# A change to a kernel

A Trainium2 kernel in raw Bass. Each change is traced through the code before it is run; then its result is given, and at the end why.

## The inputs

From the reference program:

~~~python
D_MODEL = 1024
BATCH = 1
SEQ = 256
DEPTH = 1
GRID_W = 64
MEM_LEN = 256
HG_HEADS = 8
HG_DIM = 128
HG_WIDTH = HG_HEADS * HG_DIM
HG_CHUNK = 64
NA_HEADS = 8
NA_DIM = 64
NA_WIDTH = NA_HEADS * NA_DIM
NA_KH = 8
NA_KW = 16
CA_HEADS = 4
CA_DIM = 128
CA_WIDTH = CA_HEADS * CA_DIM
N_BRANCH = 3
D_FF = 2816
CONV_W = 3
EPS = 1e-6
F_FLOOR = 1e-12
MASK_NEG = -1e30
IN_SIZES = (HG_WIDTH,) * 5 + (NA_WIDTH,) * 3 + (CA_WIDTH,) + (D_MODEL,) * N_BRANCH
IN_COLS = sum(IN_SIZES)
DEPTH_2 = 2
N_MIXERS = 2
N_RWKV_LAYERS = (DEPTH_2 + 1) // 2
N_GMLP_LAYERS = DEPTH_2 // 2
N_MEM = 256
RWKV_HEAD = 64
RWKV_HEADS = D_MODEL // RWKV_HEAD
LORA_DECAY = 64
LORA_AAA = 64
LORA_GATE = 160
GN_EPS = 64e-5
GMLP_CHUNK = 128
GMLP_WIDTH = 2 * D_MODEL
GMLP_GROUP_DIM = 128
GMLP_GROUPS = GMLP_WIDTH // GMLP_GROUP_DIM
XATTN_HEADS = 4
XATTN_HEAD_DIM = D_MODEL // XATTN_HEADS
RMS_EPS = 1e-6
_drawn_inputs = setup_inputs
def setup_inputs(seed=0):
    out = dict(first_inputs(seed))
    for name, value in second_inputs(seed + 1).items():
        if name != "x":
            out[name + "_2"] = value
    return out
def setup_inputs(seed=0):
    import zlib
    import numpy as np
    out = dict(_drawn_inputs(seed))
    spreads = {}
    factors = {'norm_mix': 3.487,
     'hg_gnorm': 4.847,
     'na_rpb': 3.557,
     'mem_norm': 8.0,
     'conv_b': 5.129,
     'mem_norm_2': 6.436,
     'xattn_norm_2': 8.0,
     'rwkv_w1_2': 4.467,
     'rwkv_w2_2': 4.595,
     'rwkv_k_k_2': 3.447,
     'rwkv_ln_b_2': 8.0,
     'gmlp_v_norm_2': 6.969,
     'ffn2_norm_2': 3.661,
     'gmlp_b_s_2': 2.883}
    for name, (base, spread) in spreads.items():
        noise = np.random.default_rng([zlib.crc32(name.encode()), seed]).standard_normal(out[name].shape)
        drawn = base * np.exp(spread * noise) if base else spread * noise
        out[name] = __import__('jax').numpy.asarray(drawn.astype(out[name].dtype))
    for name, factor in factors.items():
        out[name] = (out[name] * factor).astype(out[name].dtype)
    return out
~~~

## The kernel

This version passes the check below. Parts that the changes do not touch are left out, as marked.

~~~python
from contextlib import ExitStack
import numpy as np
import concourse.bass as bass
from concourse import mybir
F32 = mybir.dt.float32
F32R = mybir.dt.float32r
I32 = mybir.dt.int32
ALU = mybir.AluOpType
ACT = mybir.ActivationFunctionType
AX = mybir.AxisListType.X
P = 128
D = 1024
KT = D // P
T = 256
TB = T // P
FF = 2816
FIT = FF // 256
FP = KT * T
HG_H, HG_D = 8, 128
NA_H, NA_D, NA_COLS, NA_WIN = 8, 64, 64, 16
CA_H, CA_D = 4, 128
XA_H, XA_D = 4, 256
RW_H, RW_D, CH = 16, 64, 64
NCH = T // CH
GM_W, GM_G = 2048, 16
# ... lines 26 to 29 left out
LEVELS = (32, 16, 8, 4, 2, 1)
# ... lines 31 to 36 left out
COL_EPS, COL_GN_EPS = 40, 41
PARAMS = [
# ... lines 39 to 44 left out
PCOL = {}
_at = 0
for _name, _n in PARAMS:
    PCOL[_name] = _at
# ... lines 49 to 58 stand in the diff
    ("mem_k", 2, 2), ("mem_v", 2, 2), ("w_in", 40, 40), ("na_o", 4, 2), ("ca_o", 4, 2), ("hg_o", 4, 4),
    ("w_out", 4, 4), ("ffn0", 22, 33), ("ffn1", 22, 33), ("rw_r", 4, 4), ("rw_k", 4, 4), ("rw_v", 4, 4),
    ("lora", 0, 3), ("rw_o", 4, 4), ("mem2_k", 4, 4), ("mem2_v", 4, 4), ("xq0", 4, 4), ("xo0", 4, 4),
# ... lines 62 to 64 left out
SEG, BLK = {}, {}
# ... lines 66 to 75 left out
NORM = {n: i for i, n in enumerate(
    ["mem", "mix0", "ffn0", "ffn1", "mix1", "mem2", "x0", "ffn2", "ffn3", "mix2", "x1", "ffn4", "fin2"])}
LATE = ("ffn0", "ffn1", "x0", "ffn2", "ffn3", "x1", "ffn4")
PLAIN = {n: i for i, n in enumerate(n for n in NORM if n not in LATE)}
SEM_NAMES = """
consts_in x_in mem_in mem2_in bias_in rows_in out_done piece_done high_done low_done op_high op_low u_evac
# ... lines 82 to 91 stand in the diff
    pass
class Link:
# ... lines 94 to 100 left out
        self.iv, self.start, self.per = i * per, self.n, per
# ... lines 102 to 104 left out
def build(nc, a):
    ctx = ExitStack()
    with ctx:
# ... lines 108 to 110 left out
        def both(name, pages=1):
            at = -(-nc.sbuf_base // 32) * 32
            plain = sb(name, [P, pages * FP])
# ... lines 114 to 118 left out
        t.sq, (t.sq_r,) = both("sq")
        t.work, (t.work_r,) = both("work")
# ... lines 121 to 123 left out
        t.pages, t.page_r = both("pages", N_PAGES)
        t.page = [t.pages[:, i * FP:(i + 1) * FP] for i in range(N_PAGES)]
        t.const = sb("const", [P, N_CONST])
# ... lines 127 to 130 left out
        t.pc = sb("pc", [P, KT * NCH])
        t.zrow = ctx.enter_context(nc.sbuf_tensor("zrow", [P, P], mybir.dt.bfloat16))
        t.ps = ctx.enter_context(nc.psum_tensor("ps", [P, 8, 512], F32))
# ... lines 134 to 148 left out
        @block.gpsimd
        def _(pool):
# ... lines 151 to 156 stand in the diff
def tiles(ap, n=KT):
    return ap.rearrange("p (n t) -> p n t", n=n)
def load_program(sp, a, t, s):
    def load(n, slot, first=False):
        if not first:
            sp.wait_ge(s["low_done"], n * 2 - 2)
        src = a.stream[n] if isinstance(n, int) else a.stream[bass.ds(n, 1)].rearrange("a p n -> p (a n)")
# ... lines 164 to 166 left out
    sp.dma_start(t.const[:], a.consts).then_inc(s["consts_in"], 16)
# ... lines 168 to 170 left out
    def bias(n):
        row, h = n // NA_H, n % NA_H
        part = slice(NA_COLS * (1 - row % 2), NA_COLS * (2 - row % 2))
# ... lines 174 to 186 left out
def tensor_program(pe, t, s):
    ps = t.ps
    def split_mm(out, w, act, start, stop, weights_move=False):
        for q, (x, y) in enumerate(((0, 0), (0, 1), (1, 0))):
            left, right = (act[y], w[x]) if weights_move else (w[x], act[y])
# ... lines 192 to 200 left out
    def up_block(n, bank, b, act, name=None):
        bank_free(n)
        for hf in range(2):
            w = piece(b, hf)
            for kk in range(4):
                k = 4 * hf + kk
                operand_part(name, k)
                for j in range(2):
                    cols = slice(kk * 256 + j * P, kk * 256 + (j + 1) * P)
# ... lines 210 to 213 left out
    def token_block(n, bank, b, act, name=None):
# ... lines 215 to 282 left out
        for bank in range(4, 8):
# ... lines 284 to 294 left out
        parts, hid = (piece(last, 0), piece(last, 1)), hidden_parts(t, 0)
# ... lines 296 to 303 left out
    def attention(g0, heads, q, k, v, kcs, dcs, dst_rows, bias=None):
# ... lines 305 to 368 left out
    for i, (level, hh) in enumerate(HG_STEPS):
# ... lines 370 to 392 left out
    for h in range(HG_H):
        for qb in range(TB):
            for b in range(TB):
                kept = (t.page[14] if b == qb else t.page[15])[:, (h * 2 + b) * P:(h * 2 + b + 1) * P]
# ... lines 397 to 417 left out
    for bank, i, w in ((4, 3, [[x[:, 0:P] for x in y] for y in first]),
                       (5, 4, [[x[:, 0:P] for x in y] for y in first]),
                       (6, 5, [[x[:, P:] for x in y] for y in first]),
                       (7, 5, [[x[:, k * P:(k + 1) * P] for k in range(KT)] for x in gate2])):
# ... lines 422 to 428 left out
    for which in range(3):
# ... lines 430 to 439 left out
        for j in range(KT):
            out = ps[:, 4 + j // 2, (j % 2) * T:(j % 2 + 1) * T]
            cols = slice(j * P, (j + 1) * P)
# ... lines 443 to 449 left out
        if which == 0:
            mm.then_inc(s["lora_mm"], 1)
        else:
            mm.then_inc(s["piece_done"], which)
    for q in range(4):
        if q == 0:
            pe.wait_ge(s["rw_bonus_in"], 1)
        pe.matmul(ps[:, q, :], cst(t, "head_ones"), t.work[:, q * 512:(q + 1) * 512],
                  start=True, stop=True).then_inc(s["rw_bonus_sum"], 1)
    for q in range(12):
        src = (t.page[9], t.page[5], t.page[6])[q // 4]
        b, c0 = q % 4 // 2, q % 2 * 4
        if q == 0:
            pe.wait_ge(s["lora_out"], 3)
            pe.wait_ge(s["rw_dec"], 1)
        if q >= 4:
            pe.wait_ge(s["rw_t_sb"], q - 3)
        for c in range(4):
            mm = pe.transpose(ps[:, 4 + q % 4, c * P:(c + 1) * P],
# ... lines 469 to 581 stand in the diff
    project("rw_o", (t.page_r[10], t.page_r[7]), first=2, n=2)
    mem_parts = (t.page_r[4], t.page_r[3])
# ... lines 584 to 662 left out
HG_STEPS = [(level, hh) for level in (64, *LEVELS, 128, "same") for hh in range(2)]
def hg_buf(t, i):
    buf = t.page[13] if i % 2 == 0 else t.page[6]
    return buf[:, 1024:2048], buf[:, 0:1024]
def att_buf(t, g):
# ... lines 668 to 694 stand in the diff
    rows = {
        "mem": (t.page[0], (s["mem_in"], 16, 0), ("mem_norm", 0), t.page[1]),
# ... lines 697 to 714 left out
def scalar_program(act, a, t, s):
    ps = t.ps
# ... lines 717 to 732 left out
    def operand_high(name, src, dst, ready, width=512):
# ... lines 734 to 737 left out
    def norm_squares(name, dst, halves=(0, 1)):
# ... lines 739 to 746 left out
    def log_root(dst, src, scale, col, var_read):
        f(dst, src, ACT.Ln, scale=scale, bias=t.stat[:, col:col + 1]).then_inc(s[var_read], 1)
# ... lines 749 to 756 left out
    def joint_root(name):
        log, inv, var, log2, std = fin_tiles(t)
# ... lines 759 to 762 left out
        f(inv, log, ACT.Exp, scale=-1.0).then_inc(s["fin_inv"], 1)
        f(std, log, ACT.Exp, scale=-0.5).then_inc(s["fin_std"], 1)
        act.wait_ge(s["norm_var"], NORM[name] + 1)
        f(log2, var, ACT.Ln, scale=1.0 / D, bias=eps).then_inc(s["fin_log2"], 1)
# ... lines 767 to 788 left out
    def take(n, bank, b, dst, func=ACT.Copy):
# ... lines 790 to 794 left out
    def take_run(seg, page, first=0, n=4, func=ACT.Copy):
# ... lines 796 to 812 left out
    def attention(g0, heads, scale, cols, dst, chores=()):
        def exp(g):
            buf, st = att_buf(t, g), (g % 2) * 8
# ... lines 816 to 818 left out
            for qb in range(TB):
                src = ps[:, 4 + g % 2, qb * 256:(qb + 1) * 256]
                ins = f(buf[:, qb * 256:(qb + 1) * 256], src, ACT.Exp, bias=t.stat[:, st + 2 + qb:st + 3 + qb],
                        scale=scale, accum_out=t.stat[:, st + 4 + qb:st + 5 + qb])
# ... lines 823 to 856 left out
        f(t.page[src], t.page[src], ACT.Sigmoid, scale=-1.0).then_inc(s["hg_sig"], 1)
# ... lines 858 to 870 left out
    for i, (level, hh) in enumerate(HG_STEPS):
# ... lines 872 to 935 left out
    def conv_middle(st, tile, k, half):
        act.wait_ge(s["u_evac"], st * 2 + (SEG["ffn0"] + half + 1))
        for j in (2 * half, 2 * half + 1):
            col = tile + (j % 2 + FF // P * (j // 2))
# ... lines 940 to 983 left out
    for which, name in ((0, "rwkv_w0_2"), (1, "rwkv_a0_2")):
        if which:
            act.wait_ge(s["piece_done"], 2 * BLK["lora"] + 4)
        else:
            act.wait_ge(s["lora_mm"], 1)
# ... lines 989 to 992 left out
        if which == 0:
            for q in range(4):
                c = slice(q * 512, (q + 1) * 512)
                act.wait_ge(s["rw_kk"], q + 1)
                f(t.page[15][:, c], t.page[1][:, c], ACT.Square).then_inc(s["rw_kk2"], 1)
    RATE = float(np.exp(-0.5))
    act.wait_ge(s["rw_cum"], 1)
    f(t.page[3], t.page[3], ACT.Exp, scale=-RATE).then_inc(s["rw_exp"], 1)
    f(t.page[4], t.page[2], ACT.Exp, scale=RATE).then_inc(s["rw_exp"], 1)
    f(t.page[10], t.page[2], ACT.Exp, scale=-RATE).then_inc(s["rw_exp"], 1)
    for q in range(4):
        act.wait_ge(s["rw_kkfloor"], q + 1)
        f(t.h[:, q * 512:(q + 1) * 512], t.h[:, q * 512:(q + 1) * 512], ACT.Ln).then_inc(s["rw_kkln"], 1)
    for q in range(4):
        act.wait_ge(s["rw_kkln"], q + 1)
        f(t.h[:, q * 512:(q + 1) * 512], t.h[:, q * 512:(q + 1) * 512], ACT.Exp,
          scale=-0.5).then_inc(s["rw_kkvar"], 1)
    act.wait_ge(s["piece_done"], 2 * BLK["lora"] + 6)
    f(t.page[13][:, 0:1024].rearrange("p (a b) -> p a b", a=2), ps[:, 4:6, :], ACT.Copy)
    f(t.page[13][:, 1024:].rearrange("p (a b) -> p a b", a=2), ps[:, 6:8, :], ACT.Copy).then_inc(s["lora_out"], 1)
    highs("lora", 1, 2)
    for q in range(12):
        dst = (t.page[1], t.page[2], t.page[4])[q // 4]
# ... lines 1016 to 1039 stand in the diff
        f(t.sq[:, c], t.page[8][:, c], ACT.Square).then_inc(s["rw_sq"], 1)
# ... lines 1041 to 1047 stand in the diff
        f(t.page[2][:, c], t.page[2][:, c], ACT.Exp, scale=-0.5).then_inc(s["rw_std"], 1)
    operand_high("rw_o", t.page[7], t.page_r[10], lambda q: act.wait_ge(s["rw_out"], q + 1))
    norm_squares("mem2", t.sq)
# ... lines 1051 to 1054 left out
    take_tokens("mem2_v", t.page[15], D)
# ... lines 1056 to 1078 left out
    act.wait_ge(s["gm_vvar"], 1)
    f(t.stat[:, 18:20], t.stat[:, 18:20], ACT.Sqrt).then_inc(s["gm_vstd"], 1)
    for page in range(2):
# ... lines 1082 to 1090 left out
def vector_program(dve, t, s):
    ps = t.ps
    norms = norm_table(t, s)
    link = Link(dve, s["dve_chain"])
    ts, tt, stt = dve.tensor_scalar, dve.tensor_tensor, dve.scalar_tensor_tensor
# ... lines 1096 to 1117 left out
    def norm_parts(name, squares, halves=(0, 1)):
# ... lines 1119 to 1158 left out
    def residual(seg, first=0, n=4, then=None):
        for k in range(first, first + n):
            n_ = SEG[seg] + k
# ... lines 1162 to 1170 left out
    def ffn_residual(f_, scale, then=None):
# ... lines 1172 to 1177 left out
    def attention(g0, heads, scale, cols, dst, chores=()):
# ... lines 1179 to 1273 left out
        level, hh = HG_STEPS[i]
# ... lines 1275 to 1306 left out
            dve.tensor_copy(eh[:, :, 1], cf[:, :, 1]).then_inc(s["hg_expo"], 1)
# ... lines 1308 to 1311 left out
        level, hh = HG_STEPS[i]
# ... lines 1313 to 1321 left out
        level, hh = HG_STEPS[i]
        half = slice(hh * 1024, (hh + 1) * 1024)
        bank = 4 + 2 * (i % 2)
        dve.wait_ge(s["hg_sc"], i + 1)
        if level in (64, 128):
            dst = t.page[14 if level == 64 else 15][:, half]
            dve.tensor_copy(dst.rearrange("p (a c) -> p a c", a=2), ps[:, bank:bank + 2, :]).then_inc(s["hg_kept"], 1)
# ... lines 1329 to 1374 left out
        log, inv, var, log2, std = fin_tiles(t)
# ... lines 1376 to 1425 left out
    def conv_taps(st, tile, k, half):
        dve.wait_ge(s["conv_mid"], st * 2 + (half + 1))
        for tap in (0, 2):
            for j in (2 * half, 2 * half + 1):
                col = tile + (j % 2 + FF // P * (j // 2)) + (PCOL["conv_w"] + 44 * tap)
# ... lines 1431 to 1500 left out
    for q in range(4):
        dve.wait_ge(s["rw_kksum"], q + 1)
        ts(t.h[:, q * 512:(q + 1) * 512], ps[:, q, :], 1e-24, None, ALU.max).then_inc(s["rw_kkfloor"], 1)
# ... lines 1504 to 1512 left out
    for q in range(4):
        c = slice(q * 512, (q + 1) * 512)
        dve.wait_ge(s["rw_kkvar"], q + 1)
# ... lines 1516 to 1522 left out
    ins.then_inc(s["rw_bonus_in"], 1)
    dve.wait_ge(s["rw_bonus_in"], 1)
    dve.wait_ge(s["rw_exp"], 3)
# ... lines 1526 to 1528 left out
    dve.tensor_copy(t.pc[:, :].rearrange("p (a b) -> p a b", b=1),
                    t.page[10].rearrange("p (a b) -> p a b", b=CH)[:, :, CH - 1:CH])
    tt(t.page[7], t.page[7], t.page[10], ALU.mult).then_inc(s["rw_dec"], 1)
    for q in range(4):
        c = slice(q * 512, (q + 1) * 512)
        dve.wait_ge(s["rw_bonus_sum"], q + 1)
        ins = tt(t.page[0][:, c], ps[:, q, :], t.page[9][:, c], ALU.mult)
# ... lines 1536 to 1595 stand in the diff
        link(tt(t.page[8][:, c], t.page[8][:, c], t.page[2][:, c], ALU.mult))
        for k in (2 * q, 2 * q + 1):
            ck = slice(k * T, (k + 1) * T)
            ins = ts(t.page[8][:, ck], t.page[8][:, ck], par(t, "rwkv_ln_w_2", k), par(t, "rwkv_ln_b_2", k),
                     ALU.mult, ALU.add)
        link(ins)
        link(tt(t.page[8][:, c], t.page[8][:, c], t.page[0][:, c], ALU.add))
# ... lines 1603 to 1629 left out
    cols = lambda ap: ap.rearrange("p (g c) -> p g c", g=GM_G)
# ... lines 1631 to 1651 left out
    for page in range(2):
        operand_low(f"gm{page}", t.page[7 + page], t.page_r[10 + page], t.page_r[7 + page])
    for q in range(4):
# ... lines 1655 to 1657 left out
        tt(t.x[:, c], ps[:, (SEG["gm_o"] + q) % BANKS, :], t.x[:, c], ALU.add).then_inc(s["u_evac"], 1)
# ... lines 1659 to 1662 left out
def pool_program(pool, t, s):
    for col, value in ((COL_EPS, EPS), (COL_GN_EPS, GN_EPS)):
# ... lines 1665 to 1668 left out
    for page in (14, 15):
        table = t.page[page].rearrange("p (n c) -> p n c", c=NA_COLS)
        window = t.const[:, C_WINDOW:C_WINDOW + NA_COLS].unsqueeze(1).broadcast_to([P, 32, NA_COLS])
        pool.tensor_tensor(table, table, window, ALU.add).then_inc(s["bias_ready"], 1)
    for i, (level, hh) in enumerate(HG_STEPS):
# ... lines 1674 to 1676 left out
        v = lambda ap: ap.rearrange("p (g two m) -> p g two m", two=2, m=level)
        eg = v(hg_buf(t, i)[0])
        pool.wait_ge(s["hg_exp"], i + 1)
        pool.tensor_tensor(eg[:, :, 0], eg[:, :, 0], v(t.page[2][:, half])[:, :, 0], ALU.mult)
        pool.tensor_tensor(eg[:, :, 1], eg[:, :, 1], v(t.page[3][:, half])[:, :, 1], ALU.mult).then_inc(s["hg_keys"], 1)
    gains, squares = par(t, "gain_fin", 0, KT), par(t, "gain_fin", KT, KT)
    pool.tensor_tensor(gains, par(t, "norm_final", 0, KT), par(t, "ffn1_norm_2", 0, KT), ALU.mult).then_inc(s["fin_gain"], 1)
    pool.tensor_tensor(squares, par(t, "norm_final", 0, KT), par(t, "norm_final", 0, KT), ALU.mult).then_inc(s["fin_gain"], 1)
    pool.wait_ge(s["fin_gain"], 2)
# ... lines 1686 to 1709 stand in the diff
    put("head_ones", r // RW_D == c // RW_D)
# ... lines 1711 to 1720 stand in the diff
    start = np.clip(q - NA_WIN // 2, 0, NA_COLS - NA_WIN)
    out[:, C_WINDOW:] = np.where((k >= start) & (k < start + NA_WIN), 0.0, NEG)
    return out
def feature_major(x):
    n, d = x.shape
    return np.ascontiguousarray(x.T.reshape(d // P, P, n).transpose(1, 0, 2).reshape(P, -1))
def k_blocks(w, cols=256):
# ... lines 1728 to 1733 left out
def ffn_blocks(up, down):
    a, b = k_blocks(up[:, :FF]), k_blocks(up[:, FF:])
    c = list(down.reshape(FIT, 2, P, D).transpose(0, 2, 1, 3).reshape(FIT, P, 2 * D))
    blocks = [a[0], b[0]]
# ... lines 1738 to 1740 left out
def weight_stream(i):
# ... lines 1742 to 1752 left out
    parts = {
# ... lines 1754 to 1766 left out
    blocks = []
# ... lines 1768 to 1771 left out
def param_table(i):
    cols = [i[name].reshape(-1, P).T for name, _ in PARAMS]
    assert [c.shape[1] for c in cols] == [n for _, n in PARAMS]
    return np.concatenate(cols, 1)
def kernel(**inputs):
# ... lines 1777 to 1792 left out
    def bias_window(h, row):
        at = h * n_dr * n_dc + (n_dr // 2 - row) * n_dc + n_dc // 2 - (NA_COLS - 1)
        return bass.AP(tensor=rpb.tensor, offset=at, ap=[[1, NA_COLS], [n_dc, kh], [1, NA_COLS]])
    a = Bag()
    a.stream, a.params, a.consts, a.mix_weights = (ap[f"in_{n}"] for n in ("stream", "params", "consts", "gmlp_w"))
# ... lines 1798 to 1803 left out
~~~

## The check

Each version is built for the chip and then run in the instruction-level simulator with its race detector on. The run must end, and the outputs must be finite and agree with the reference within bounds. A version can fail by a data race, a semaphore race, a deadlock, NaN or inf, wrong values, a read of memory that it has not written, or a refusal by the build. The simulator fills memory that was never written with NaN and refuses most reads of bytes that still belong to an earlier tile.

## Change 1, to the kernel above

~~~diff
--- before.py
+++ after.py
@@ -49,10 +49,11 @@
     _at += _n
 N_PARAM = _at
 PCOL["gain_fin"] = N_PARAM
-CONSTS = ["ident", "flip", "ones", "head_ones"] + [f"pair{m}" for m in LEVELS] + [f"upper{m}" for m in LEVELS] + [
-    "lower1", "strict", "incl", "causal"]
+CONSTS = ["ident", "flip", "ones", "head_ones"] + [f"pair{m}" for m in LEVELS] + ["causal"]
+FOLDED = ["diag"] + [f"upper{m}" for m in LEVELS] + ["lower1", "strict", "incl"]
 CCOL = {name: 128 * i for i, name in enumerate(CONSTS)}
-C_RESET = 128 * len(CONSTS)
+CCOL.update((name, 128 * len(CONSTS) + 64 * i) for i, name in enumerate(FOLDED))
+C_RESET = 128 * len(CONSTS) + 64 * len(FOLDED)
 C_WINDOW = C_RESET + T
 N_CONST = C_WINDOW + NA_COLS
 SEGMENTS = [
@@ -82,10 +83,11 @@
 att_low zero_row inner_zero hidden_made hidden_high att_high att_gates norm_sq norm_part acc_done norm_sum
 norm_var norm_std norm_out x_up gate_ready gate_scaled hidden_ready conv_mid gelu_ready dve_chain
 att_scores att_max att_exp att_prob att_turned att_turned_sb att_out lb_zero lb_exp bias_ready conv_done
-hg_sig hg_silu hg_floor hg_log rw_kk rw_zero lora_mm gm_vvar hg_expo hg_exp hg_gh hg_keys hg_sc hg_kept hg_av
+hg_sig hg_silu hg_floor hg_log rw_kk lora_mm gm_vvar hg_expo hg_exp hg_gh hg_keys hg_sc hg_kept hg_av
 hg_o hg_sq hg_var hg_varsb hg_std hg_out merged lora_mid lora_out rw_mix rw_act rw_kk2 rw_kksum rw_kkfloor
-rw_kkln rw_kkvar rw_bonus_in rw_bonus_sum rw_cum rw_exp rw_dec rw_t rw_t_sb rw_m rw_m_sb rw_lm rw_y rw_y_sb
-rw_z rw_z_sb rw_rhs rw_rhs_sb rw_u rw_u_sb rw_ds rw_s rw_yt rw_yt_sb rw_mean rw_cent rw_sq rw_var rw_varsb
+rw_kkln rw_kkvar rw_bonus_in rw_bonus_sum rw_cum rw_exp rw_dec rw_t rw_t_sb rw_lx rw_mb rw_rk rw_lt rw_lx_read rw_xx
+rw_plain rw_masked rw_lm rw_y rw_y_sb rw_z rw_z_sb rw_rhs0 rw_rhs1 rw_rhs_sb0 rw_rhs_sb1 rw_u0 rw_u1 rw_u_sb0 rw_u_sb1
+rw_ds0 rw_ds1 rw_s0 rw_s1 rw_turn rw_yt rw_yt_sb rw_mean rw_cent rw_sq rw_var rw_varsb
 rw_std rw_out fin_gain fin_log fin_inv fin_log2 fin_logs fin_std gm_vnorm gm_vstd gm_vout gm_mask gm_mix gm_mixed
 """.split()
 class Bag:
@@ -151,6 +153,8 @@
             pool_program(pool, t, s)
 def cst(t, name, rows=P):
     return t.const[0:rows, CCOL[name]:CCOL[name] + 128]
+def folded(t, name):
+    return t.const[:, CCOL[name]:CCOL[name] + CH]
 def par(t, name, i=0, n=1):
     c = PCOL[name] + i
     return t.param[:, c:c + n]
@@ -469,113 +473,183 @@
                               src[:, (c0 + c) * T + b * P:(c0 + c) * T + (b + 1) * P], cst(t, "ident"))
         mm.then_inc(s["rw_t"], 1)
     A, B, K, R = t.page[3], t.page[5], t.page[6], t.page[7]
-    def chunk_matrices(c):
-        for p, pair in enumerate((((B, A), (A, B)), ((K, A), (B, R)), ((K, R),))):
-            q = 3 * c + p
-            if q == 0:
-                pe.wait_ge(s["rw_act"], 1)
-            if q >= 2:
-                pe.wait_ge(s["rw_m_sb"], q - 1)
+    def halves(c, b):
+        return [slice(c * T + (2 * b + par) * CH, c * T + (2 * b + par + 1) * CH) for par in range(2)]
+    rows = (slice(0, CH), slice(CH, P))
+    def chunk_matrices(g, bank, pairs):
+        for j, (left, right) in enumerate(pairs):
+            for u in range(4):
+                for par, tok in enumerate(halves(2 * g + u // 2, u % 2)):
+                    for e in range(2):
+                        at_ = (4 * j + u) * CH
+                        mm = pe.matmul(ps[rows[par], bank + e, at_:at_ + CH], left[rows[e], tok], right[rows[e], tok],
+                                       start=True, stop=True)
+        return mm
+    def lower_matrices(g):
+        if g == 0:
+            pe.wait_ge(s["rw_act"], 1)
+        if g == 1:
+            pe.wait_ge(s["rw_t_sb"], 12)
+        if g >= 2:
+            pe.wait_ge(s["rw_z_sb"], inv_at(g - 2, len(LEVELS) - 2) + 1)
+        chunk_matrices(g, 4 * (g % 2) + 2, ((B, A), (A, B))).then_inc(s["rw_lx"], 1)
+    def value_matrices(g):
+        chunk_matrices(g, 4 * (g % 2), ((K, A), (B, R))).then_inc(s["rw_mb"], 1)
+    def read_matrices(g):
+        pe.wait_ge(s["rw_lx_read"], g + 1)
+        chunk_matrices(g, 4 * (g % 2) + 2, ((K, R),)).then_inc(s["rw_rk"], 1)
+    def crossed():
+        for u in range(4):
+            for turn in range(2):
+                for par in range(2):
+                    yield u, par, par ^ turn
+    def invert_y(g, lv):
+        bank, level, inv = 4 * (g % 2), rw_level(t, g), rw_inverse(t, g)
+        if lv == 0:
+            pe.wait_ge(s["rw_xx"], g + 1)
+            pe.wait_ge(s["rw_plain"], 6 * (g // 2) + 2 * (g % 2) + 2)
+        else:
+            pe.wait_ge(s["rw_z_sb"], inv_at(g, lv - 1) + 1)
+        pe.wait_ge(s["rw_lm"], inv_at(g, lv) + 1)
+        for u, par, e in crossed():
+            at_, x = (4 * e + u) * CH, e * 512 + u * CH
+            mm = pe.matmul(ps[rows[par], bank + e, u * CH:(u + 1) * CH], level[rows[par], at_:at_ + CH],
+                           inv[rows[par], x:x + CH], start=True, stop=True)
+        mm.then_inc(s["rw_y"], 1)
+    def invert_z(g, lv):
+        bank, y, inv = 4 * (g % 2) + 2, rw_product(t, g), rw_inverse(t, g)
+        if lv == 0:
+            pe.wait_ge(s["rw_plain"], 6 * (g // 2) + 5 + g % 2)
+        pe.wait_ge(s["rw_y_sb"], inv_at(g, lv) + 1)
+        for turned in range(0 if lv < len(LEVELS) - 2 else 1, 2):
+            for u, par, e in crossed():
+                at_, x = (4 * e + u) * CH, e * 512 + 256 + u * CH
+                made, kept = y[rows[par], at_:at_ + CH], inv[rows[par], x:x + CH]
+                left, right = (made, kept) if turned else (kept, made)
+                mm = pe.matmul(ps[rows[par], bank + e, turned * 256 + u * CH:turned * 256 + (u + 1) * CH],
+                               left, right, start=True, stop=True)
+        mm.then_inc(s["rw_z"], 1)
+    for g in range(0, KT // 2, 2):
+        for stage in (lower_matrices, value_matrices, read_matrices):
+            stage(g)
+            stage(g + 1)
+        for lv in range(len(LEVELS) - 1):
+            invert_y(g, lv)
+            invert_y(g + 1, lv)
+            invert_z(g, lv)
+            invert_z(g + 1, lv)
+    vt, bt, kt_, usb = t.page[1], t.page[2], t.page[4], t.page[5]
+    def token_cols(b, c, e):
+        return slice(b * D + c * P + e * RW_D, b * D + c * P + (e + 1) * RW_D)
+    def used(b, c, e):
+        at_ = b * D + scan_col(c, e)
+        return slice(at_, at_ + CH)
+    def value_part(n_, c, e):
+        par, b = n_ % 2, n_ // 2
+        at_ = b * 256 + c % 4 * CH
+        return pe.matmul(ps[rows[par], 2 * (c // 4) + e, at_:at_ + CH], unit(RW_M(t), c, e, b)[rows[par]],
+                         vt[rows[par], token_cols(b, c, e)], start=n_ < 2 and c % 4 == 0, stop=False,
+                         skip_group_check=True)
+    def key_part(n_, p):
+        po, b = rows[n_ % 2], n_ // 2
+        for c in stream(p):
             for e in range(2):
-                hp = slice(RW_D * e, RW_D * (e + 1))
-                for j, (left, right) in enumerate(pair):
-                    for b in range(TB):
-                        tok = slice(c * T + b * P, c * T + (b + 1) * P)
-                        mm = pe.matmul(ps[:, 2 * (q % 2) + e, (2 * j + b) * P:(2 * j + b + 1) * P],
-                                       left[hp, tok], right[hp, tok], start=True, stop=True)
-            mm.then_inc(s["rw_m"], 1)
-    def invert_y(c, lv):
-        q, buf = inv_at(c, lv), inv_buf(t, c)
-        if lv == 0:
-            pe.wait_ge(s["rw_m_sb"], 3 * c + 3)
-        else:
-            pe.wait_ge(s["rw_z_sb"], q - 1)
-        pe.wait_ge(s["rw_lm"], q + 1)
-        if q == 0:
-            pe.wait_ge(s["rw_t_sb"], 12)
-        for j in range(4):
-            mm = pe.matmul(ps[:, 4 + 2 * (c % 2), j * P:(j + 1) * P], buf.lm[:, j * P:(j + 1) * P],
-                           buf.x[:, j * P:(j + 1) * P], start=True, stop=True)
-        mm.then_inc(s["rw_y"], 1)
-    def invert_z(c, lv):
-        q, buf, xt = inv_at(c, lv), inv_buf(t, c), inv_xt(t, c)
-        pe.wait_ge(s["rw_y_sb"], q + 1)
-        if lv < len(LEVELS) - 2:
-            for j in range(4):
-                pe.matmul(ps[:, 4 + 2 * (c % 2), j * P:(j + 1) * P], xt[:, j * P:(j + 1) * P],
-                          buf.y[:, j * P:(j + 1) * P], start=True, stop=True)
-        for j in range(4):
-            mm = pe.matmul(ps[:, 5 + 2 * (c % 2), j * P:(j + 1) * P], buf.y[:, j * P:(j + 1) * P],
-                           xt[:, j * P:(j + 1) * P], start=True, stop=True)
-        mm.then_inc(s["rw_z"], 1)
-    for c in range(0, KT, 2):
-        chunk_matrices(c)
-        chunk_matrices(c + 1)
-        for lv in range(len(LEVELS) - 1):
-            invert_y(c, lv)
-            invert_y(c + 1, lv)
-            invert_z(c, lv)
-            invert_z(c + 1, lv)
-    rhs, usb, st = t.page[5][:, 0:1024], t.page[5][:, 1024:], t.page[6][:, 0:1024]
-    vt, bt, kt_ = t.page[1], t.page[2], t.page[4]
-    def mat(base, c, e, b):
-        page = base[c // 4]
-        at_ = ((c % 4) * 4 + e * 2 + b) * P
-        return page[:, at_:at_ + P]
-    pe.wait_ge(s["rw_z_sb"], 8 * (len(LEVELS) - 1))
-    pe.wait_ge(s["rw_m_sb"], 24)
-    pe.wait_ge(s["rw_zero"], 1)
-    for n_ in range(NCH):
-        b, po = n_ // 2, slice(CH * (n_ % 2), CH * (n_ % 2 + 1))
-        if n_ > 0:
-            pe.wait_ge(s["rw_s"], n_)
-        for c in range(KT):
-            out = ps[po, c // 4, (c % 4) * P:(c % 4 + 1) * P]
-            tok = slice(c * T + n_ * CH, c * T + (n_ + 1) * CH)
-            pe.matmul(out, A[:, tok], st[:, c * P:(c + 1) * P], start=True, stop=False, skip_group_check=True)
+                at_ = c % 4 * CH
+                pe.matmul(ps[rows[e], 6 + p, at_:at_ + CH], kt_[po, token_cols(b, c, e)], vt[po, token_cols(b, c, e)],
+                          start=at_ == 0, stop=False, skip_group_check=True)
+    def stream(p):
+        return range(4 * p, 4 * p + 4)
+    def state_part(n_, p):
+        par, b = n_ % 2, n_ // 2
+        pe.wait_ge(s[f"rw_s{p}"], n_)
+        for c in stream(p):
+            tok = halves(c, b)[par]
             for e in range(2):
-                mm = pe.matmul(out[:, e * CH:(e + 1) * CH], mat(RW_MT(t), c, e, b)[:, po],
-                               vt[:, b * D + c * P + e * RW_D:b * D + c * P + (e + 1) * RW_D],
-                               start=False, stop=e == 1, skip_group_check=True)
-        mm.then_inc(s["rw_rhs"], 1)
-        for c in range(KT):
-            pe.matmul(ps[:, 4 + c // 2, (c % 2) * T + n_ * CH:(c % 2) * T + (n_ + 1) * CH],
-                      st[:, c * P:(c + 1) * P], R[:, c * T + n_ * CH:c * T + (n_ + 1) * CH],
-                      start=n_ == 0 and c % 2 == 0, stop=False, skip_group_check=True)
-        pe.wait_ge(s["rw_rhs_sb"], 2 * (n_ + 1))
+                at_ = b * 256 + c % 4 * CH
+                mm = pe.matmul(ps[rows[par], 2 * p + e, at_:at_ + CH], A[rows[e], tok],
+                               rw_state(t, n_)[rows[e], c * CH:(c + 1) * CH], start=False, stop=True,
+                               skip_group_check=True)
+        mm.then_inc(s[f"rw_rhs{p}"], 1)
+    def solve(n_, p):
+        par, b = n_ % 2, n_ // 2
+        pe.wait_ge(s[f"rw_rhs_sb{p}"], n_ + 1)
+        for c in stream(p):
+            for e in range(2):
+                at_, out_ = scan_col(c, e), scan_col(c % 4, e)
+                mm = pe.matmul(ps[rows[par], 4 + p, out_:out_ + CH], rw_turned(t, c, e, b)[rows[par]],
+                               rw_rhs(t)[rows[par], at_:at_ + CH], start=True, stop=True)
+        mm.then_inc(s[f"rw_u{p}"], 1)
+    def push(n_, p):
+        par, b = n_ % 2, n_ // 2
+        pe.wait_ge(s[f"rw_u_sb{p}"], n_ + 1)
+        for c in stream(p):
+            for e in range(2):
+                at_ = c % 4 * CH
+                mm = pe.matmul(ps[rows[e], 6 + p, at_:at_ + CH], bt[rows[par], token_cols(b, c, e)],
+                               usb[rows[par], used(b, c, e)], start=False, stop=True, skip_group_check=True)
+        mm.then_inc(s[f"rw_ds{p}"], 1)
+    begun = set()
+    def read(n_, c, e, left, right):
+        key = (c // 2, e)
+        at_ = c % 2 * T + n_ * CH
+        mm = pe.matmul(ps[rows[e], c // 2, at_:at_ + CH], left, right, start=key not in begun, stop=False,
+                       skip_group_check=True)
+        begun.add(key)
+        return mm
+    def read_tokens(turn):
+        for b in range(TB):
+            for source, matrix in ((vt, RW_RK(t)), (usb, RW_RB(t))):
+                for c in range(4):
+                    for e in range(2):
+                        for par in range(2):
+                            c_ = c + 4 * (par ^ turn)
+                            cols = token_cols(b, c_, e) if source is vt else used(b, c_, e)
+                            mm = read(2 * b + par, c_, e, source[rows[par], cols], unit(matrix, c_, e, b)[rows[par]])
+        return mm
+    def read_state(n_):
         for c in range(KT):
             for e in range(2):
-                cols = slice(c * P + e * RW_D, c * P + (e + 1) * RW_D)
-                mm = pe.matmul(ps[po, 2 + c // 4, (c % 4) * P + e * CH:(c % 4) * P + (e + 1) * CH],
-                               mat(RW_TT(t), c, e, b)[:, po], rhs[:, cols], start=True, stop=True,
-                               skip_group_check=True)
-        mm.then_inc(s["rw_u"], 1)
-        pe.wait_ge(s["rw_u_sb"], 2 * (n_ + 1))
+                mm = read(n_, c, e, rw_state(t, n_)[rows[e], c * CH:(c + 1) * CH],
+                          R[rows[e], halves(c, n_ // 2)[n_ % 2]])
+        return mm
+    pe.wait_ge(s["rw_masked"], 3 * (KT // 2))
+    for g in range(KT // 2):
+        pe.wait_ge(s["rw_z_sb"], inv_at(g, len(LEVELS) - 2) + 1)
+    for p in range(2):
+        for b in range(TB):
+            for c in stream(p):
+                for turn in range(2):
+                    for par in range(2):
+                        mm = value_part(2 * b + par, c, par ^ turn)
+        mm.then_inc(s[f"rw_rhs{p}"], 1)
+    for p in range(2):
+        key_part(0, p)
+    for n_ in range(NCH):
+        for p in range(2):
+            if n_ > 0:
+                state_part(n_, p)
+            if 0 < n_ < NCH - 1:
+                key_part(n_, p)
+        for p in range(2):
+            solve(n_, p)
         if n_ < NCH - 1:
-            for c in range(KT):
-                out = ps[:, c // 4, (c % 4) * P:(c % 4 + 1) * P]
-                cols = slice(c * P, (c + 1) * P)
-                full = slice(b * D + c * P, b * D + (c + 1) * P)
-                pe.matmul(out, bt[po, full], usb[po, cols], start=True, stop=False, skip_group_check=True)
-                mm = pe.matmul(out, kt_[po, full], vt[po, full], start=False, stop=True, skip_group_check=True)
-            mm.then_inc(s["rw_ds"], 1)
-        if n_ % 2:
-            for c in range(KT):
-                for e in range(2):
-                    out = ps[e * RW_D:(e + 1) * RW_D, 4 + c // 2, (c % 2) * T + b * P:(c % 2) * T + (b + 1) * P]
-                    cols = slice(c * P + e * RW_D, c * P + (e + 1) * RW_D)
-                    pe.matmul(out, vt[:, b * D + cols.start:b * D + cols.stop], mat(RW_RKT(t), c, e, b),
-                              start=False, stop=False, skip_group_check=True)
-                    mm = pe.matmul(out, usb[:, cols], mat(RW_RBT(t), c, e, b), start=False,
-                                   stop=False, skip_group_check=True)
-    mm.then_inc(s["rw_yt"], 1)
+            for p in range(2):
+                push(n_, p)
+    for n_ in range(1, NCH):
+        mm = read_state(n_)
+    mm.then_inc(s["rw_turn"], 1)
+    for p in range(2):
+        pe.wait_ge(s[f"rw_u_sb{p}"], NCH)
+    for turn in range(2):
+        pe.wait_ge(s["rw_turn"], turn + 1)
+        read_tokens(turn).then_inc(s["rw_yt" if turn else "rw_turn"], 1)
     for q in range(4):
         pe.wait_ge(s["rw_yt_sb"], q + 1)
-        pe.matmul(ps[:, q, :], cst(t, "head_ones"), t.page[8][:, q * 512:(q + 1) * 512],
+        pe.matmul(ps[:, 4 + q, :], cst(t, "head_ones"), t.page[8][:, q * 512:(q + 1) * 512],
                   start=True, stop=True).then_inc(s["rw_mean"], 1)
     for q in range(4):
         pe.wait_ge(s["rw_sq"], q + 1)
-        pe.matmul(ps[:, q, :], cst(t, "head_ones"), t.sq[:, q * 512:(q + 1) * 512],
+        pe.matmul(ps[:, 4 + q, :], cst(t, "head_ones"), t.sq[:, q * 512:(q + 1) * 512],
                   start=True, stop=True).then_inc(s["rw_var"], 1)
     project("rw_o", (t.page_r[10], t.page_r[7]), n=2, name="rw_o")
     norm_sum("mem2")
@@ -668,27 +742,38 @@
     return t.page[13][:, (g % 2) * 512:(g % 2 + 1) * 512]
 def att_turned(t, g):
     return t.page[13][:, 1024 + (g % 2) * 512:1024 + (g % 2 + 1) * 512]
-def inv_at(c, lv):
-    return c // 2 * 2 * (len(LEVELS) - 1) + 2 * lv + c % 2
-def inv_buf(t, c):
-    buf = t.sq[:, :] if c % 2 == 0 else t.work[:, :]
-    parts = Bag()
-    parts.lt, parts.lm, parts.x, parts.y = (buf[:, i:i + 512] for i in range(0, 2048, 512))
-    return parts
+def inv_at(g, lv):
+    return g // 2 * 2 * (len(LEVELS) - 1) + 2 * lv + g % 2
+def unit(page, c, e, b):
+    at = (c // 2 * 8 + e * 4 + c % 2 * 2 + b) * CH
+    return page[:, at:at + CH]
+def group(page, g):
+    return page[:, g * 512:(g + 1) * 512]
+def RW_M(t):
+    return t.page[8]
+def RW_RB(t):
+    return t.page[10]
+def RW_RK(t):
+    return t.page[11]
+def rw_lower(t, g):
+    return group(t.page[15], g)
+def rw_level(t, g):
+    return group(t.sq[:, :], g % 2)
+def rw_product(t, g):
+    return group(t.sq[:, :], 2 + g % 2)
+def rw_inverse(t, g):
+    return (t.page[12], t.page[14])[g // 2][:, g % 2 * 1024:(g % 2 + 1) * 1024]
+def rw_turned(t, c, e, b):
+    at = e * 512 + 256 + (c % 2 * 2 + b) * CH
+    return rw_inverse(t, c // 2)[:, at:at + CH]
+def rw_rhs(t):
+    return t.page[9][:, 0:1024]
+def rw_state(t, n):
+    return t.page[6][:, (n - 1) * 512:n * 512]
+def scan_col(c, e):
+    return c // 4 * 512 + e * 256 + c % 4 * CH
 def fin_tiles(t):
     return tuple(t.page[4][:, i * T:(i + 1) * T] for i in range(5))
-def stack(pages, c):
-    return pages[c // 4][:, (c % 4) * 512:(c % 4 + 1) * 512]
-def RW_MT(t):
-    return t.page[8], t.page[9]
-def RW_RBT(t):
-    return t.page[10], t.page[11]
-def RW_RKT(t):
-    return t.page[12], t.page[14]
-def RW_TT(t):
-    return t.page[15], t.h[:, :]
-def inv_xt(t, c):
-    return stack(RW_TT(t), c)
 def norm_table(t, s):
     x, h, seg = t.x[:, :], t.h[:, :], SEG
     up = lambda n, f: (s["x_up"], 4 * f + 2, 2)
@@ -1016,24 +1101,36 @@
         b, half = q % 4 // 2, q % 2
         act.wait_ge(s["rw_t"], q + 1)
         f(dst[:, b * D + half * 512:b * D + (half + 1) * 512], ps[:, 4 + q % 4, :], ACT.Copy).then_inc(s["rw_t_sb"], 1)
-    for c0 in range(0, KT, 2):
+    def plain(made, g, bank, col, page):
+        act.wait_ge(s[made], g + 1)
+        f(group(page, g).rearrange("p (e n) -> p e n", e=2), ps[:, bank:bank + 2, col:col + 256],
+          ACT.Copy).then_inc(s["rw_plain"], 1)
+    for g0 in range(0, KT // 2, 2):
+        for g in (g0, g0 + 1):
+            plain("rw_mb", g, 4 * (g % 2), 0, RW_M(t))
+            plain("rw_mb", g, 4 * (g % 2), 256, RW_RB(t))
+        for g in (g0, g0 + 1):
+            plain("rw_rk", g, 4 * (g % 2) + 2, 0, RW_RK(t))
         for lv in range(len(LEVELS) - 1):
-            for c in (c0, c0 + 1):
-                act.wait_ge(s["rw_y"], inv_at(c, lv) + 1)
-                f(inv_buf(t, c).y, ps[:, 4 + 2 * (c % 2), :], ACT.Copy).then_inc(s["rw_y_sb"], 1)
+            for g in (g0, g0 + 1):
+                bank = 4 * (g % 2)
+                act.wait_ge(s["rw_y"], inv_at(g, lv) + 1)
+                f(rw_product(t, g).rearrange("p (e n) -> p e n", e=2), ps[:, bank:bank + 2, 0:256],
+                  ACT.Copy).then_inc(s["rw_y_sb"], 1)
     for n_ in range(NCH):
-        po = slice(CH * (n_ % 2), CH * (n_ % 2 + 1))
-        act.wait_ge(s["rw_rhs"], n_ + 1)
-        f(t.page[5][po, 512:1024], ps[po, 1, :], ACT.Copy, scale=-1.0).then_inc(s["rw_rhs_sb"], 1)
-        act.wait_ge(s["rw_u"], n_ + 1)
-        f(t.page[5][po, 1536:2048], ps[po, 3, :], ACT.Copy).then_inc(s["rw_u_sb"], 1)
+        b, po = n_ // 2, slice(CH * (n_ % 2), CH * (n_ % 2 + 1))
+        act.wait_ge(s["rw_rhs1"], n_ + 1)
+        f(rw_rhs(t)[po, 512:1024].rearrange("p (e n) -> p e n", e=2), ps[po, 2:4, b * 256:(b + 1) * 256],
+          ACT.Copy, scale=-1.0).then_inc(s["rw_rhs_sb1"], 1)
+        act.wait_ge(s["rw_u1"], n_ + 1)
+        f(t.page[5][po, b * D + 512:(b + 1) * D], ps[po, 5, :], ACT.Copy).then_inc(s["rw_u_sb1"], 1)
     act.wait_ge(s["rw_yt"], 1)
     act.dma_start(t.page[3], a.mem2_t).then_inc(s["mem2_in"], 16)
     act.dma_start(t.page[5], a.bias_rows).then_inc(s["rows_in"], 16)
     act.dma_start(t.page[6], a.gain_rows).then_inc(s["rows_in"], 16)
     act.dma_start(t.page[9], a.mix_weights).then_inc(s["rows_in"], 16)
     for q in range(4):
-        f(t.page[8][:, q * 512:(q + 1) * 512], ps[:, 4 + q, :], ACT.Copy).then_inc(s["rw_yt_sb"], 1)
+        f(t.page[8][:, q * 512:(q + 1) * 512], ps[:, q, :], ACT.Copy).then_inc(s["rw_yt_sb"], 1)
     for q in range(4):
         c = slice(q * 512, (q + 1) * 512)
         act.wait_ge(s["rw_cent"], q + 1)
@@ -1041,7 +1138,7 @@
     for q in range(4):
         c = slice(q * 512, (q + 1) * 512)
         act.wait_ge(s["rw_var"], q + 1)
-        log_root(t.page[2][:, c], ps[:, q, :], 1.0 / RW_D, COL_GN_EPS, "rw_varsb")
+        log_root(t.page[2][:, c], ps[:, 4 + q, :], 1.0 / RW_D, COL_GN_EPS, "rw_varsb")
     for q in range(4):
         c = slice(q * 512, (q + 1) * 512)
         act.wait_ge(s["rw_varsb"], q + 1)
@@ -1536,60 +1633,56 @@
     ins.then_inc(s["rw_act"], 1)
     low(BLK["lora"] + 1)
     low(BLK["lora"] + 2)
-    def matrices(q, j):
-        bank = 2 * (q % 2)
-        return ps[:, bank:bank + 2, j * 256:(j + 1) * 256].rearrange("p e (b c) -> p e b c", b=2)
     def view(ap):
-        return ap.rearrange("p (e b c) -> p e b c", e=2, b=2)
+        return ap.rearrange("p (e n j) -> p e n j", e=2, j=CH)
+    def made(bank, j):
+        return ps[:, bank:bank + 2, j * 256:(j + 1) * 256].rearrange("p e (n j) -> p e n j", j=CH)
     def mask(name):
-        return cst(t, name).unsqueeze(1).unsqueeze(1).broadcast_to([P, 2, 2, P])
-    def chunk_matrices(c):
-        buf, xt = inv_buf(t, c), inv_xt(t, c)
-        q = 3 * c
-        dve.wait_ge(s["rw_m"], q + 1)
-        link(tt(view(buf.lt), matrices(q, 0), mask("strict"), ALU.mult))
-        link(tt(view(buf.x), matrices(q, 1), mask("lower1"), ALU.mult))
-        tt(view(buf.x), mask("ident"), view(buf.x), ALU.subtract)
-        link(tt(view(xt), view(buf.lt), mask("upper1"), ALU.mult))
-        tt(view(xt), mask("ident"), view(xt), ALU.subtract).then_inc(s["rw_m_sb"], 1)
-        dve.wait_ge(s["rw_m"], q + 2)
-        tt(view(stack(RW_MT(t), c)), matrices(q + 1, 0), mask("strict"), ALU.mult)
-        tt(view(stack(RW_RBT(t), c)), matrices(q + 1, 1), mask("incl"), ALU.mult).then_inc(s["rw_m_sb"], 1)
-        dve.wait_ge(s["rw_m"], q + 3)
-        tt(view(stack(RW_RKT(t), c)), matrices(q + 2, 0), mask("incl"), ALU.mult).then_inc(s["rw_m_sb"], 1)
-    dve.wait_ge(s["rw_t_sb"], 12)
-    for c0 in range(0, KT, 2):
-        chunk_matrices(c0)
-        chunk_matrices(c0 + 1)
+        return folded(t, name).unsqueeze(1).unsqueeze(1).broadcast_to([P, 2, 4, CH])
+    def first_inverse(g):
+        bank, lower, inv = 4 * (g % 2) + 2, rw_lower(t, g), rw_inverse(t, g)
+        part = inv.rearrange("p (e k n j) -> p e k n j", e=2, k=2, j=CH)
+        dve.wait_ge(s["rw_lx"], g + 1)
+        tt(view(lower), made(bank, 0), mask("strict"), ALU.mult).then_inc(s["rw_lt"], 1)
+        tt(part[:, :, 0], made(bank, 1), mask("lower1"), ALU.mult).then_inc(s["rw_lx_read"], 1)
+        dve.wait_ge(s["rw_lt"], g + 1)
+        link(tt(part[:, :, 1], view(lower), mask("upper1"), ALU.mult))
+        blocks = inv.rearrange("p (n j) -> p n j", j=CH)
+        tt(blocks, folded(t, "diag").unsqueeze(1).broadcast_to([P, 16, CH]), blocks,
+           ALU.subtract).then_inc(s["rw_xx"], 1)
+    for g0 in range(0, KT // 2, 2):
+        first_inverse(g0)
+        first_inverse(g0 + 1)
         for lv in range(len(LEVELS) - 1):
-            for c in (c0, c0 + 1):
-                buf, xt = inv_buf(t, c), inv_xt(t, c)
-                dve.wait_ge(s["rw_z"], inv_at(c, lv) + 1)
-                if lv < len(LEVELS) - 2:
-                    tt(buf.x, buf.x, ps[:, 4 + 2 * (c % 2), :], ALU.subtract)
-                tt(xt, xt, ps[:, 5 + 2 * (c % 2), :], ALU.subtract).then_inc(s["rw_z_sb"], 1)
-    dve.memset(t.page[5][:, 0:1024], 0.0)
-    dve.memset(t.page[6][:, 0:1024], 0.0).then_inc(s["rw_zero"], 1)
-    state, delta = t.page[6][:, 0:1024], t.page[6][:, 1024:2048]
+            for g in (g0, g0 + 1):
+                at_ = 0 if lv < len(LEVELS) - 2 else 256
+                inv = rw_inverse(t, g).rearrange("p (e n) -> p e n", e=2)[:, :, at_:]
+                bank = 4 * (g % 2) + 2
+                dve.wait_ge(s["rw_z"], inv_at(g, lv) + 1)
+                tt(inv, inv, ps[:, bank:bank + 2, at_:], ALU.subtract).then_inc(s["rw_z_sb"], 1)
+    def new_state(n_, p):
+        cols = slice(p * 256, (p + 1) * 256)
+        blocks = lambda ap: ap.rearrange("p (c i) -> p c i", i=CH)
+        out, gained = rw_state(t, n_ + 1)[:, cols], ps[:, 6 + p, 0:256]
+        pc = t.pc[:, :].rearrange("p (c n) -> p c n", n=NCH)[:, 4 * p:4 * p + 4, n_:n_ + 1].broadcast_to([P, 4, CH])
+        dve.wait_ge(s[f"rw_ds{p}"], n_ + 1)
+        if n_:
+            link(tt(out, gained, rw_state(t, n_)[:, cols], ALU.add))
+        tt(blocks(out), blocks(out if n_ else gained), pc, ALU.mult).then_inc(s[f"rw_s{p}"], 1)
     for n_ in range(NCH):
-        po = slice(CH * (n_ % 2), CH * (n_ % 2 + 1))
-        dve.wait_ge(s["rw_rhs"], n_ + 1)
-        ts(t.page[5][po, 0:512], ps[po, 0, :], -1.0, None, ALU.mult).then_inc(s["rw_rhs_sb"], 1)
-        dve.wait_ge(s["rw_u"], n_ + 1)
-        dve.tensor_copy(t.page[5][po, 1024:1536], ps[po, 2, :]).then_inc(s["rw_u_sb"], 1)
-        if n_ == NCH - 1:
-            break
-        dve.wait_ge(s["rw_ds"], n_ + 1)
-        blocks = lambda ap: ap.rearrange("p (c i) -> p c i", i=P)
-        link(tt(blocks(delta), ps[:, 0:2, :].rearrange("p a (c i) -> p (a c) i", i=P),
-                cst(t, "head_ones").unsqueeze(1).broadcast_to([P, KT, P]), ALU.mult))
-        link(tt(state, state, delta, ALU.add))
-        pc = t.pc[:, :].rearrange("p (c n) -> p c n", n=NCH)[:, :, n_:n_ + 1].broadcast_to([P, KT, P])
-        tt(blocks(state), blocks(state), pc, ALU.mult).then_inc(s["rw_s"], 1)
+        b, po = n_ // 2, slice(CH * (n_ % 2), CH * (n_ % 2 + 1))
+        dve.wait_ge(s["rw_rhs0"], n_ + 1)
+        ts(rw_rhs(t)[po, 0:512].rearrange("p (e n) -> p e n", e=2), ps[po, 0:2, b * 256:(b + 1) * 256],
+           -1.0, None, ALU.mult).then_inc(s["rw_rhs_sb0"], 1)
+        dve.wait_ge(s["rw_u0"], n_ + 1)
+        dve.tensor_copy(t.page[5][po, b * D:b * D + 512], ps[po, 4, :]).then_inc(s["rw_u_sb0"], 1)
+        if n_ < NCH - 1:
+            new_state(n_, 0)
+            new_state(n_, 1)
     for q in range(4):
         c = slice(q * 512, (q + 1) * 512)
         dve.wait_ge(s["rw_mean"], q + 1)
-        stt(t.page[8][:, c], ps[:, q, :], -1.0 / RW_D, t.page[8][:, c], ALU.mult, ALU.add).then_inc(s["rw_cent"], 1)
+        stt(t.page[8][:, c], ps[:, 4 + q, :], -1.0 / RW_D, t.page[8][:, c], ALU.mult, ALU.add).then_inc(s["rw_cent"], 1)
     for q in range(4):
         c = slice(q * 512, (q + 1) * 512)
         dve.wait_ge(s["rw_std"], q + 1)
@@ -1686,24 +1779,42 @@
     pool.wait_ge(s["hg_gh"], len(HG_STEPS))
     pool.tensor_copy(t.page[3][:, 0:KT * P].rearrange("p (k m) -> p k m", k=KT),
                      squares.unsqueeze(2).broadcast_to([P, KT, P])).then_inc(s["fin_gain"], 1)
-    for c0 in range(0, KT, 2):
+    def wide(ap):
+        return ap.rearrange("p (n j) -> p n j", j=CH)
+    def mask(name):
+        return folded(t, name).unsqueeze(1).broadcast_to([P, 8, CH])
+    def masked(page, g, name, ready):
+        pool.wait_ge(s["rw_plain"], ready)
+        matrix = wide(group(page, g))
+        pool.tensor_tensor(matrix, matrix, mask(name), ALU.mult).then_inc(s["rw_masked"], 1)
+    for g0 in range(0, KT // 2, 2):
+        done = 3 * g0
         for lv in range(len(LEVELS) - 1):
-            for c in (c0, c0 + 1):
-                q, buf = inv_at(c, lv), inv_buf(t, c)
+            for g in (g0, g0 + 1):
                 if lv == 0:
-                    pool.wait_ge(s["rw_m_sb"], 3 * c + 1)
+                    pool.wait_ge(s["rw_lt"], g + 1)
                 else:
-                    pool.wait_ge(s["rw_y"], q - 1)
+                    pool.wait_ge(s["rw_y"], inv_at(g, lv - 1) + 1)
                 m = LEVELS[len(LEVELS) - 2 - lv]
-                v = lambda ap: ap.rearrange("p (n c) -> p n c", c=P)
-                pool.tensor_tensor(v(buf.lm), v(buf.lt), cst(t, f"upper{m}").unsqueeze(1).broadcast_to([P, 4, P]),
+                pool.tensor_tensor(wide(rw_level(t, g)), wide(rw_lower(t, g)), mask(f"upper{m}"),
                                    ALU.mult).then_inc(s["rw_lm"], 1)
+            if lv == 1:
+                masked(RW_M(t), g0, "strict", done + 1)
+                masked(RW_RB(t), g0, "incl", done + 2)
+            if lv == 2:
+                masked(RW_M(t), g0 + 1, "strict", done + 3)
+                masked(RW_RB(t), g0 + 1, "incl", done + 4)
+            if lv == 3:
+                masked(RW_RK(t), g0, "incl", done + 5)
+                masked(RW_RK(t), g0 + 1, "incl", done + 6)
 def constants():
     i = np.arange(P)
     r, c = i[:, None], i[None, :]
     out = np.zeros((P, N_CONST), np.float32)
     def put(name, mask):
         out[:, CCOL[name]:CCOL[name] + P] = mask
+    def fold(name, mask):
+        out[:, CCOL[name]:CCOL[name] + CH] = np.where(r < CH, mask[:, :CH], mask[:, CH:])
     put("ident", r == c)
     put("flip", (r + c == P - 1) * NA_D ** 0.5)
     put("ones", np.ones((P, P)))
@@ -1711,10 +1822,11 @@
     for m in LEVELS:
         pair = (r // (2 * m) == c // (2 * m)) & (r // m != c // m)
         put(f"pair{m}", pair)
-        put(f"upper{m}", pair & (r < c))
-    put("lower1", (r // 2 == c // 2) & (r > c))
-    put("strict", (r // CH == c // CH) & (r < c))
-    put("incl", (r // CH == c // CH) & (r <= c))
+        fold(f"upper{m}", pair & (r < c))
+    fold("diag", r == c)
+    fold("lower1", (r // 2 == c // 2) & (r > c))
+    fold("strict", (r // CH == c // CH) & (r < c))
+    fold("incl", (r // CH == c // CH) & (r <= c))
     put("causal", r <= c)
     out[:, C_RESET:C_RESET + T] = (np.arange(T) % CH != 0)[None, :]
     q, k = (P - 1 - np.arange(P))[:, None] % NA_COLS, np.arange(NA_COLS)[None, :]
~~~

### Trace

1. The hunks in order.
   - Constants: `strict`, `incl`, `lower1`, `upper*` and a new `diag` become 64 columns wide. `C_RESET` becomes 1408 + 640 = 2048, where it was 2560.
   - Semaphores: nine names go, nineteen come.
   - `folded` is added.
   - PE: 64x64 matrices in four groups g. The inverse uses banks 4(g%2)..+3, the scan all eight, the reads 0-3, and mean and variance 4-7.
   - Helpers: `rw_lower` is page 15, level and product are `sq`, inverses pages 12/14, M/RB/RK pages 8/10/11, rhs page 9, states page 6.
   - ACT: `plain` copies, `y` copies, half the scan, y out of banks 0-3, `log_root` from 4-7.
   - DVE: `first_inverse`, z updates, half the scan, `new_state`.
   - Pool: level masks plus `masked`.
   - Constants builder: `fold`.

2. Constants. `np.where(r < CH, mask[:, :CH], mask[:, CH:])` gives each row its own diagonal 64-block, so `diag` is the local identity. `pair*`, `causal`, `head_ones` and `ident` stay 128 wide for `cst`. Any use of a folded name through `cst` in omitted lines cannot be seen.

3. Names. `for par in range(2)` in the body of `tensor_program` makes `par` local there. Does printed PE code call `par(t, ...)`? It calls only `cst`, and the omitted PE lines are unseen. `vector_program` assigns no `par`, so its `par(t, "rwkv_ln_w_2", k)` is still the function.

4. Indices. `chunk_matrices` writes unit u at `(4*j+u)*CH` in bank+e, with u = 2(c%2)+b. `plain` copies this to g*512 + e*256 + u*64, and `unit` gives `(c//2*8 + e*4 + c%2*2 + b)*CH`, the same place. `rw_inverse` is (e, k, n, j): X at e*512+u*64 and its transpose 256 later, as `invert_y`, `invert_z` and `rw_turned` read it. DVE shapes are [P,2,4,64] with three free dims on both sides, and the z update is [P,2,512], or [P,2,256] on the last trip. Pool operands are all SBUF.

5. Starting banks. `lower_matrices(0)` writes 2,3 after `rw_act`; g=1 writes 6,7 after `rw_t_sb` 12. `value_matrices` takes 0,1 and then 4,5, later in PE order. The DVE wait for `rw_t_sb` 12 is removed: what did it guard? The transposes read pages 9, 5 and 6. DVE now writes 15 and 12 first, and page 9 and states in page 6 only in the scan, after PE waits on all twelve evacuations. ACT writes 8/10/11 behind its own twelve copies. The loss is harmless.

6. Pages 8, 10, 11. ACT writes them after `rw_mb`/`rw_rk`, which follow `rw_act`. Page 10's printed DVE readers precede `rw_dec`, waited for by PE before the transposes. The last earlier reader of page 11 is not printed.

7. Inverse, first trip. `read_matrices(0)` overwrites banks 2,3 once `rw_lx_read` is 1, set by the second DVE read. `rw_plain` counts M0, RB0, M1, RB1, RK0, RK1 as 1..6. `invert_y(0,0)` asks 2, g=1 asks 4; `invert_z` asks 5 and 6. For g=2 the first is 8, matching two M/RB copies after six. Each reused bank is drained first.

8. Later trips. `inv_at(g,lv)` = 10(g//2)+2lv+g%2. `lower_matrices(2)` waits `rw_z_sb` 9, `(3)` waits 10. `value_matrices(2)` reuses 0,1, drained because `invert_z(0,4)` waited for `rw_y_sb`. The scan waits 9, 10, 19, 20, and twenty increments exist. Level buffers: Pool at lv waits `rw_y` of lv-1. For g=2 it waits `rw_lt` 3, which DVE gives after the `rw_z` waits of the previous pair. Product: y(lv) follows z(lv-1) on PE, so ACT's rewrite is safe.

9. DVE dependencies in `first_inverse`. The subtract reads both halves. The second is covered by `link`; the first was written two instructions earlier with only `rw_lx_read`. The Trainium skill says the Vector queue is strict FIFO but warns that its drain does not make same-engine read-after-write safe and that a semaphore does. Here a later instruction's completion is awaited through `link`, and `rw_lt` covers `lower`. On a FIFO engine that completion comes after the earlier write's.

10. Pool masks. `masked` waits done+1..done+6, done = 0 or 6, matching the copy order. There are 6 per pair, 12 in all, equal to `3 * (KT // 2)`. ACT issues the six copies before any y copy, and PE makes their matrices before `invert_y`, so no cycle arises.

11. Row tiles. The skill says two unordered TensorE writes from different row tiles of one tiling mode into one bank and quadrant collide. `chunk_matrices` pairs row half e with bank+e. Inverse, solve and value products read row half `par` and write output half `par`, so quadrants differ. `key_part` and `push` share one `par` per n. `read_tokens` sends par 0 and 1 to different bank pairs, with `rw_turn` waits at 1 and 2 between arrangements. Changes elsewhere have evacuation waits between.

12. Accumulation bits. `value_part` starts at b=0, c%4==0 once for each bank 2p+e and half. Later columns find clear bits, and `state_part` adds. `key_part` restarts each half of bank 6+p at c%4==0 after `rw_s{p}` reached n, so DVE has read the old sum; `push` adds. In the reads, `begun` starts each (bank, e) in `read_state(1)`. Columns n=0 stay clear, so the V product overwrites and the U product adds. The absent zero state is thus right.

13. Scan values. n=0: value parts bring `rw_rhs{p}` to 1; DVE takes banks 0,1,4 and ACT 2,3,5, never sharing one. n=1: `state_part` waits `rw_s{p}` 1 and raises `rw_rhs{p}` to 2. n=3: no key or push, rhs reaches 4, u_sb reaches 4. State: `new_state(0)` is gained*pc, later (gained + old)*pc. The old state was already waited for by PE before the `rw_ds` DVE waits for. States 1..3 fill page 6 columns 0:1536. rhs rows reused at n=2 were consumed by solve(0).

14. Tail. `read_state` overwrites banks 0-3 after solve(3,p) waited `rw_rhs_sb{p}` 4, so the readers are done. `rw_yt` reaches 1 only after turn 1, covering PE's reads of pages 3, 5, 6, 9 before the DMAs. Means go to 4-7, whose u and ds readers finished. Variance overwrites after `rw_sq`, behind `rw_cent`. `rw_o` operands depend on `rw_std`, issued by ACT after every `log_root` read.

15. Weighing. No fault was found in the printed lines. The riskiest access is `read_state` restarting banks 0-3, closed by `pe.wait_ge(s[f"rw_rhs_sb{p}"], n_ + 1)`. What remains is unseen: earlier users of pages 8, 11 and 12, folded names in omitted code, and the full semaphore total. The forecast is a pass.

Verdict before the run: it passes the check (chance of passing: 80 in 100).

### Result

The version passed the check. It also gave the right result on a Trainium2 chip.

## Why change 1 passed

A near version failed with a data race:

~~~text
PsumBankConflict: PSUM bank conflict (core 0): PE WRITE(ps) and the earlier PE WRITE(ps) both use PSUM bank 6, partitions 0-31, and nothing orders them: the earlier instruction is PE instruction #8279 and engine PE is only synchronized with PE instructions through #8214. PSUM collision: two Tensor Engine matmuls from different row tiles (stationary operands at SBUF partitions 0 and 64, tiling mode 64x64) write the same PSUM bank quadrant (partitions 0-63 and 0-63) without ordering. The PE array runs different row tiles of one tiling mode concurrently; on trn2 this is NRT error 1004 (PSUM_COLLISION) at 4 or more fp32 columns per matmul and silently wrong sums at 1-2 columns.
[cut]
~~~

From that version to this one (the hunks that bear on the fault; 3 others are left out):

~~~diff
--- before.py
+++ after.py
@@ -551,9 +551,11 @@
                          vt[rows[par], token_cols(b, c, e)], start=n_ < 2 and c % 4 == 0, stop=False,
                          skip_group_check=True)
-    def key_part(n_, c, e, start):
-        par, b = n_ % 2, n_ // 2
-        at_ = n_ % 2 * 256 + c % 4 * CH
-        return pe.matmul(ps[rows[e], 6 + c // 4, at_:at_ + CH], kt_[rows[par], token_cols(b, c, e)],
-                         vt[rows[par], token_cols(b, c, e)], start=start, stop=False, skip_group_check=True)
+    def key_part(n_, p):
+        po, b = rows[n_ % 2], n_ // 2
+        for c in stream(p):
+            for e in range(2):
+                at_ = c % 4 * CH
+                pe.matmul(ps[rows[e], 6 + p, at_:at_ + CH], kt_[po, token_cols(b, c, e)], vt[po, token_cols(b, c, e)],
+                          start=at_ == 0, stop=False, skip_group_check=True)
     def stream(p):
         return range(4 * p, 4 * p + 4)
@@ -583,5 +585,5 @@
         for c in stream(p):
             for e in range(2):
-                at_ = n_ % 2 * 256 + c % 4 * CH
+                at_ = c % 4 * CH
                 mm = pe.matmul(ps[rows[e], 6 + p, at_:at_ + CH], bt[rows[par], token_cols(b, c, e)],
                                usb[rows[par], used(b, c, e)], start=False, stop=True, skip_group_check=True)
@@ -621,17 +623,12 @@
                         mm = value_part(2 * b + par, c, par ^ turn)
         mm.then_inc(s[f"rw_rhs{p}"], 1)
-    for c in range(4):
-        for e in range(2):
-            for par in range(2):
-                for p in range(2):
-                    key_part(p ^ par, c + 4 * p, e, c == 0 and par == 0)
+    for p in range(2):
+        key_part(0, p)
     for n_ in range(NCH):
         for p in range(2):
             if n_ > 0:
                 state_part(n_, p)
-            if n_ == 2:
-                for c in stream(p):
-                    for e in range(2):
-                        key_part(n_, c, e, c % 4 == 0)
+            if 0 < n_ < NCH - 1:
+                key_part(n_, p)
         for p in range(2):
             solve(n_, p)
@@ -1667,5 +1664,5 @@
         cols = slice(p * 256, (p + 1) * 256)
         blocks = lambda ap: ap.rearrange("p (c i) -> p c i", i=CH)
-        out, gained = rw_state(t, n_ + 1)[:, cols], ps[:, 6 + p, n_ % 2 * 256:(n_ % 2 + 1) * 256]
+        out, gained = rw_state(t, n_ + 1)[:, cols], ps[:, 6 + p, 0:256]
         pc = t.pc[:, :].rearrange("p (c n) -> p c n", n=NCH)[:, 4 * p:4 * p + 4, n_:n_ + 1].broadcast_to([P, 4, CH])
         dve.wait_ge(s[f"rw_ds{p}"], n_ + 1)
~~~

Banks 6 and 7 are the weak point. `key_part` and `push` write output half `rows[e]` of bank `6 + p` from a stationary at row half `rows[n_ % 2]`, so two chunks of different parity hit the same quadrants from different row tiles. The deciding rule, from the Trainium skill's PSUM page and from the message, is that such writes need ordering.

Here one chunk has one parity. The next chunk's `key_part(n_, p)` follows `state_part(n_, p)`, whose `pe.wait_ge(s[f"rw_s{p}"], n_)` is met only after DVE waited for `rw_ds{p}`, attached to the last `push` matmul. The column `at_ = c % 4 * CH` is simply reused.

The near version kept both parities in one bank, at `n_ % 2 * 256 + c % 4 * CH`. Its opening loop ran `key_part(p ^ par, c + 4 * p, e, c == 0 and par == 0)`: for p=0, chunk 0 (partition 0) and chunk 1 (partition 64) both went to bank 6 with no wait between. Separate columns do not help, since the conflict is per bank and quadrant. The message reports bank 6 and stationary partitions 0 and 64. It names no source lines, so this loop is the likely pair.

The trace in hindsight. The forecast was right. Step 11 decided it: "`key_part` and `push` share one `par` per n", with step 12's `rw_s{p}` ordering.

False: step 1's "nineteen come". The list gains twenty-one names: eight from `rw_lx` to `rw_masked`, twelve with suffix 0 or 1, and `rw_turn`.

Step 11's "Changes elsewhere have evacuation waits between" was not shown for `value_part` against `state_part`, which use opposite row halves in one bank when e differs from par. The `rw_s{p}` wait covers it: it comes after `rw_rhs{p}` reached 1.

Steps 2, 3, 6 and 15 left doubts on omitted lines: folded names, `par`, earlier page users and the semaphore total. The pass settles the build and the checked race and value questions; the chip run gave the right result.

To carry over. When 64-row matmuls replace 128-row ones, list for each PSUM bank and output quadrant the stationary start partitions that write it in one tiling mode, and find a completion wait or an explicit drain wherever that partition changes; disjoint columns are not enough.
